# A change to a kernel

A Trainium2 kernel in raw Bass for eight cores. Each change is traced through the code before it is run; then its result is given, and at the end why.

## The inputs

From the reference program:

~~~python
D_MODEL = 1024
BATCH = 32
SEQ = 2048
DEPTH = 2
GRID_W = 64
CTX_LEN = 256
D_MIX = D_MODEL
EPS = 1e-6
HEAD_DIM = 64
ATT_HEADS = 8
ATT_KV_HEADS = 2
ATT_GROUP = ATT_HEADS // ATT_KV_HEADS
ATT_WIDTH = ATT_HEADS * HEAD_DIM
WINDOW = 128
ATT_BLOCK = 128
ROPE_BASE = 10000.0
GLA_HEADS = 4
GLA_DV = 64
GLA_DK = 32
GLA_WIDTH = GLA_HEADS * GLA_DV
GLA_GATE_RANK = 16
GLA_GATE_NORM = 16.0
GLA_CHUNK = 64
CONV_WIDTH = D_MIX - ATT_WIDTH - GLA_WIDTH
CONV_K = 3
N_EXPERTS = 16
N_GROUPS = 4
EXPERTS_PER_GROUP = N_EXPERTS // N_GROUPS
TOP_K = 2
D_EXPERT = D_MODEL // 2
IN_SIZES = (ATT_WIDTH, ATT_KV_HEADS * HEAD_DIM, ATT_KV_HEADS * HEAD_DIM,
            GLA_HEADS * GLA_DK, GLA_HEADS * GLA_DK, GLA_WIDTH, GLA_WIDTH, GLA_GATE_RANK, GLA_GATE_RANK,
            CONV_WIDTH, CONV_WIDTH, CONV_WIDTH)
N_IN = sum(IN_SIZES)
kernel_name = 'hybrid_dit_swa_gla_shortconv_grouped_moe'
def setup_inputs(seed: int = 0) -> dict:
    key = jax.random.key(seed)
    ks = jax.random.split(key, 22)
    def nrm(k, shape, scale):
        return jax.random.normal(k, shape, jnp.float32) * scale
    return {
        'x': nrm(ks[0], (BATCH, SEQ, D_MODEL), 1.0),
        'c': nrm(ks[1], (BATCH, D_MODEL), 1.0),
        'ctx': nrm(ks[2], (BATCH, CTX_LEN, D_MODEL), 1.0),
        'c_ctx': nrm(ks[3], (D_MODEL,), 1.0),
        'w_ada': nrm(ks[4], (DEPTH, D_MODEL, 6 * D_MODEL), 0.3 * D_MODEL ** -0.5),
        'b_ada': nrm(ks[5], (DEPTH, 6 * D_MODEL), 0.05),
        'norm_mix_g': 1.0 + nrm(ks[6], (DEPTH, D_MODEL), 0.05),
        'norm_ffn_g': 1.0 + nrm(ks[7], (DEPTH, D_MODEL), 0.05),
        'w_in': nrm(ks[8], (DEPTH, D_MODEL, N_IN), D_MODEL ** -0.5),
        'q_norm_g': 1.0 + nrm(ks[9], (DEPTH, HEAD_DIM), 0.05),
        'k_norm_g': 1.0 + nrm(ks[10], (DEPTH, HEAD_DIM), 0.05),
        'attn_sink': nrm(ks[11], (DEPTH, ATT_HEADS), 0.5),
        'gla_gate_w': nrm(ks[12], (DEPTH, 2, GLA_GATE_RANK, GLA_HEADS * GLA_DK), GLA_GATE_RANK ** -0.5),
        'gla_gate_b': nrm(ks[13], (DEPTH, 2, GLA_HEADS * GLA_DK), 0.1),
        'gla_norm_g': 1.0 + nrm(ks[14], (DEPTH, GLA_DV), 0.05),
        'conv_w': nrm(ks[15], (DEPTH, CONV_K, CONV_WIDTH), CONV_K ** -0.5),
        'w_out': nrm(ks[16], (DEPTH, D_MIX, D_MODEL), D_MIX ** -0.5),
        'w_router': nrm(ks[17], (D_MODEL, N_EXPERTS), D_MODEL ** -0.5),
        'b_router': nrm(ks[18], (N_EXPERTS,), 0.01),
        'w_gate_e': nrm(ks[19], (DEPTH, N_EXPERTS, D_MODEL, D_EXPERT), D_MODEL ** -0.5),
        'w_up_e': nrm(ks[20], (DEPTH, N_EXPERTS, D_MODEL, D_EXPERT), D_MODEL ** -0.5),
        'w_down_e': nrm(ks[21], (DEPTH, N_EXPERTS, D_EXPERT, D_MODEL), D_EXPERT ** -0.5),
    }
~~~

## The kernel

This version passes the check below. Parts that the changes do not touch are left out, as marked.

~~~python
import contextlib
import numpy as np
import concourse.bass as bass
import concourse.mybir as mybir
# ... lines 5 to 10 stand in the diff
NCORES = 8
NB = 4
D = 1024
S = 2048
L = 256
T = L + S
NT = T // 128
BLKS = [(0, 256), (256, 768), (768, 1280), (1280, 1792), (1792, 2304)]
EPS = 1e-6
# ... lines 20 to 27 stand in the diff
    pstep = dims[0][0]
    base = ap.offset % pstep if pstep > 0 else ap.offset
    free = dims[1:]
    offs = [0]
    for (st, n) in free[:-1]:
        if st == 0:
# ... lines 34 to 37 left out
    keys = set()
# ... lines 39 to 44 left out
class V:
    def __init__(self, ap, keys, excl=False):
        self.ap = ap
        self.keys = tuple(keys)
        self.excl = excl
    def __getitem__(self, idx):
        return V(self.ap[idx], self.keys, self.excl)
    def re(self, pat, **kw):
        return V(self.ap.rearrange(pat, **kw), self.keys, self.excl)
    def bc(self, axis, shape):
        return V(self.ap.unsqueeze(axis).to_broadcast(list(shape)), self.keys, self.excl)
    def bcast(self, shape):
        return V(self.ap.to_broadcast(list(shape)), self.keys, self.excl)
class T_:
    def __init__(self, ap, name, G, excl=False):
        self.ap = ap
        self.name = name
        self.G = G
        self.excl = excl
    def __getitem__(self, idx):
        a = self.ap[idx]
# ... lines 66 to 73 stand in the diff
        self.nc = nc
        self.es = contextlib.ExitStack()
        self.ops = []
        self.last_w = {}
        self.readers = {}
        self.tag_cum = {}
        self.tag_sem = {}
        self.eng_sem = {}
        for e in self.ENGS:
            self.eng_sem[e] = self.es.enter_context(nc.semaphore("s_" + e))
    def sbuf(self, name, shape, dtype, G=1024):
        t = self.es.enter_context(self.nc.sbuf_tensor(name, list(shape), dtype))
        return T_(t[:], name, G)
    def psum(self, name, shape, dtype=F32, G=2048):
# ... lines 88 to 94 left out
    def op(self, eng, fn, reads=(), writes=(), dma_tag=None):
        idx = len(self.ops)
# ... lines 97 to 108 left out
        for d in deps:
            Dd = self.ops[d]
            if Dd["dma_tag"] is not None:
                waits.append(("dma", Dd["dma_tag"], self.tag_cum[Dd["dma_tag"]]))
            else:
# ... lines 114 to 116 left out
                waits.append(("eng", Dd["eng"], d))
# ... lines 118 to 120 left out
        self.ops.append(dict(eng=eng, fn=fn, waits=waits, dma_tag=dma_tag, flag=False, count=None))
# ... lines 122 to 125 left out
        for k in rk:
            if k not in wks:
                rkey = eng if dma_tag is None else ("dma", idx)
                self.readers.setdefault(k, {})[rkey] = idx
        return idx
    def wait_all_dma(self, eng, tag):
        self.ops.append(dict(eng=eng, fn=None, waits=[("dma", tag, self.tag_cum[tag])], dma_tag=None,
# ... lines 133 to 138 stand in the diff
    def transpose(self, out, in_, ident):
        return self.op("pe", lambda e: e.transpose(out.ap, in_.ap, ident.ap), reads=[in_, ident], writes=[out])
    def act(self, out, in_, func, bias=None, scale=None):
        reads = [in_]
        kw = {}
        if bias is not None:
            if isinstance(bias, V):
                reads.append(bias)
                kw["bias"] = bias.ap
            else:
                kw["bias"] = bias
        if scale is not None:
            if isinstance(scale, V):
                reads.append(scale)
                kw["scale"] = scale.ap
            else:
                kw["scale"] = scale
        return self.op("act", lambda e: e.activation(out.ap, in_.ap, func, **kw), reads=reads, writes=[out])
    def tt(self, out, a, b, op, eng="dve"):
        return self.op(eng, lambda e: e.tensor_tensor(out.ap, a.ap, b.ap, op), reads=[a, b], writes=[out])
    def ts(self, out, a, s1, op0, s2=None, op1=None, eng="dve"):
        reads = [a]
        x1 = s1
        if isinstance(s1, V):
            reads.append(s1)
            x1 = s1.ap
        x2 = s2
        if isinstance(s2, V):
            reads.append(s2)
            x2 = s2.ap
        if op1 is None:
            return self.op(eng, lambda e: e.tensor_scalar(out.ap, a.ap, x1, None, op0), reads=reads, writes=[out])
        return self.op(eng, lambda e: e.tensor_scalar(out.ap, a.ap, x1, x2, op0, op1), reads=reads, writes=[out])
    def stt(self, out, a, s, b, op0, op1, eng="dve"):
        reads = [a, b]
        x = s
        if isinstance(s, V):
            reads.append(s)
            x = s.ap
        return self.op(eng, lambda e: e.scalar_tensor_tensor(out.ap, a.ap, x, b.ap, op0, op1),
                       reads=reads, writes=[out])
    def copy(self, out, in_, eng="dve"):
        if eng == "act":
            return self.op(eng, lambda e: e.copy(out.ap, in_.ap), reads=[in_], writes=[out])
        return self.op(eng, lambda e: e.tensor_copy(out.ap, in_.ap), reads=[in_], writes=[out])
    def memset(self, out, val, eng="dve"):
        return self.op(eng, lambda e: e.memset(out.ap, val), reads=[], writes=[out])
    def reduce(self, out, in_, op, eng="dve"):
        return self.op(eng, lambda e: e.tensor_reduce(out.ap, in_.ap, AX.X, op), reads=[in_], writes=[out])
    def recip(self, out, in_):
        return self.op("dve", lambda e: e.reciprocal(out.ap, in_.ap), reads=[in_], writes=[out])
    def emit(self):
# ... lines 191 to 198 left out
        with nc.Block() as block:
            for e in self.ENGS:
                mine = [o for o in self.ops if o["eng"] == e]
                def body(eng, mine=mine, e=e):
                    waited = {}
                    for o in mine:
                        need = {}
                        for w in o["waits"]:
                            if w[0] == "dma":
                                sem = self.tag_sem[w[1]]
                                val = w[2]
                                key = ("d", w[1])
                            else:
                                sem = self.eng_sem[w[1]]
                                val = self.ops[w[2]]["count"]
                                key = ("e", w[1])
                            if key not in need or need[key][1] < val:
                                need[key] = (sem, val)
                        for key, (sem, val) in need.items():
                            if waited.get(key, 0) < val:
                                eng.wait_ge(sem, val)
                                waited[key] = val
# ... lines 221 to 233 left out
class Ring:
    def __init__(self, items):
        self.items = items
        self.i = 0
    def next(self):
        x = self.items[self.i % len(self.items)]
        self.i += 1
        return x
class Arena:
    def __init__(self, P, name, nbytes, G=1024):
        self.t = P.es.enter_context(P.nc.sbuf_tensor(name, [128, nbytes // 2], BF16))
        self.name = name
        self.G = G
        self.nbytes = nbytes
    def view(self, off, shape, dtype, parts=128):
        n = 1
        for s in shape:
            n *= s
# ... lines 252 to 259 stand in the diff
            ap = ap.rearrange("p (a b c) -> p a b c", a=shape[0], b=shape[1])
# ... lines 261 to 267 stand in the diff
        return nc.dram_tensor(name, list(shape), dt, kind="ExternalInput").ap()
    xT_d = din("xT", [nb, 128, 8, T])
    cT_d = din("cT", [128, 8, 5])
    wada_d = din("w_ada_r", [2, 48, 128, 8, 128])
    bada_d = din("b_adaT", [128, 2, 48])
    gnorm_d = din("g_normT", [128, 2, 2, 8])
# ... lines 274 to 281 left out
    cw_d = din("conv_wT", [128, 2, 2, 3])
    wout_d = din("w_out_r", [2, 128, 8, 1024])
    wr_d = din("w_router_r", [128, 8, 16])
    br_d = din("b_router_r", [128, 16])
    wg_d = din("wg_r", [2, NEXP, 128, 8, 512])
    wu_d = din("wu_r", [2, NEXP, 128, 8, 512])
# ... lines 288 to 298 stand in the diff
    (C_ONES, C_LINC, C_USTR, C_UINC, C_LSTR, C_PERM, C_BD64, C_IDB) = range(8)
    HMASK = P.sbuf("HMASK", [128, 8], F32)
    BDM = P.sbuf("BDM", [128, 256], F32)
    MOD = P.sbuf("MOD", [128, 2, 48, 5], F32, G=64)
    GS = P.sbuf("GS", [128, 2, 2, 8, 5], F32, G=64)
    GN = P.sbuf("GN", [128, 2, 2, 8], F32, G=64)
    BADA = P.sbuf("BADA", [128, 2, 48], F32, G=64)
    CT = P.sbuf("CT", [128, 8, 5], F32)
    QKG = P.sbuf("QKG", [128, 2, 2], F32)
    CW = P.sbuf("CW", [128, 2, 2, 3], F32)
    GNG = P.sbuf("GNG", [128, 2, 64], F32)
    WR32 = P.sbuf("WR32", [128, 8, 16], F32)
# ... lines 311 to 322 stand in the diff
    tmpr = Ring(TMPF)
    hfr = Ring(HF)
    def cst(i):
        return CB16[:, i, :]
    P.dma("sp", IDENT.all(), DR(cst_d[:, 11, :]), "c0")
    P.dma("pool", CB16[:, 0:8, :], DR(cst_d[:, 0:8, :]), "c1")
    P.dma("sp", HMASK.all(), DR(cst_d[:, 8, 0:8]), "c0")
    P.dma("sp", BDM.all(), DR(bdm_d), "c0")
    P.dma("sp", BADA.all(), DR(bada_d), "c0")
    P.dma("sp", GN.all(), DR(gnorm_d), "c0")
    P.dma("sp", CT.all(), DR(cT_d), "c0")
    P.dma("sp", QKG.all(), DR(qkg_d), "c0")
    P.dma("sp", CW.all(), DR(cw_d), "c0")
    P.dma("sp", GNG.all(), DR(gng_d), "c0")
# ... lines 337 to 344 stand in the diff
    P.ts(SC.all(), SC.all(), 1.0, ALU.add)
    P.recip(SC.all(), SC.all())
    P.tt(SC.all(), SC.all(), CT.all(), ALU.mult)
    WA = [U.view(i * 4096, [8, 128], F32) for i in range(3)]
    war = Ring(WA)
    wa_tags = Ring(["wa0", "wa1", "wa2"])
    for l in range(nlayers):
# ... lines 352 to 358 left out
        for n in range(48):
# ... lines 360 to 363 left out
                P.mm(PS[0][:, 0:5], w[:, k, :], SC[:, k, :], start=(k == 0), stop=(k == 7))
            P.act(MOD[:, l, n, :], PS[0][:, 0:5], AF.Identity, bias=BADA[:, l, n:n + 1], scale=1.0)
        for s in range(2):
            for c in range(8):
                P.ts(GS[:, l, s, c, :], MOD[:, l, (3 * s + 1) * 8 + c, :], 1.0, ALU.add,
                     GN[:, l, s, c:c + 1], ALU.mult)
# ... lines 370 to 376 stand in the diff
            row = 4 if bi == 0 else j
            for c in range(8):
                q = sqr.next()
                P.act(q[:, 0:n], XT[:, c, t0:t1], AF.Square)
                P.mm(PS[0][:, 0:n], cst(C_ONES), q[:, 0:n], start=(c == 0), stop=(c == 7))
            P.act(RS[:, 0:n], PS[0][:, 0:n], AF.Ln, bias=EPS, scale=1.0 / D)
            P.act(RS[:, 0:n], RS[:, 0:n], AF.Exp, scale=-0.5)
            for c in range(8):
# ... lines 385 to 402 stand in the diff
    projps = Ring([PS[2], PS[3]])
    def proj_fm(w, bi):
        t0, t1 = BLKS[bi]
        ps = projps.next()
        for k in range(8):
            P.mm(ps[:, 0:t1 - t0], w[:, k, :], HT[:, k, t0:t1], start=(k == 0), stop=(k == 7))
        return ps
    WO = U.view(53248, [2, 1024], BF16)
    def wout_partial(l, j, kc0, YT, blks):
        P.dma("pool", WO.all(), DR(wout_d[l, :, kc0:kc0 + 2, :]), "wo")
        for bi in blks:
            t0, t1 = BLKS[bi]
            n = t1 - t0
            row = 4 if bi == 0 else j
            for d in range(8):
                ps = projps.next()
# ... lines 419 to 421 left out
    def conv_group(l, j, blks_out):
# ... lines 423 to 427 left out
        for cc in range(2):
            for which, dst in ((9 + cc, CBf), (11 + cc, CCf), (13 + cc, None)):
                w = load_wfm(l, which)
                for bi in range(5):
                    t0, t1 = BLKS[bi]
                    ps = proj_fm(w, bi)
# ... lines 434 to 443 left out
    def attn_group(l, j, kv, with_ctx_out):
# ... lines 445 to 453 left out
        EX = [U.view(44544 + i * 1024, [512], BF16) for i in range(3)]
# ... lines 455 to 541 left out
        for i0 in range(0, NT, 8):
# ... lines 543 to 601 left out
    def gla_group(l, j, with_ctx_out):
# ... lines 603 to 612 left out
        yb = U2.view(5632, [256], BF16)
        EB, ENB, ESUF = gla_f32[0], gla_f32[1], gla_f32[2]
# ... lines 615 to 622 left out
        S32 = [gla_s32[0], gla_s32[1]]
        KVMS = [gla_s32[2], gla_s32[3]]
# ... lines 625 to 628 left out
        for which, dst in ((6, GQ), (7, GK), (8, GLW)):
            w = load_wfm(l, which)
            for bi in range(5):
                t0, t1 = BLKS[bi]
                ps = proj_fm(w, bi)
# ... lines 634 to 638 left out
        for i0 in range(0, NT, 8):
# ... lines 640 to 660 left out
        def stage_b(n, d):
# ... lines 662 to 665 left out
            tcol = 127 if d == 0 else 0
            sl = slice(i * 128, (i + 1) * 128)
            g = GALL[:, i, d * 128:(d + 1) * 128]
            bp = bps.next()
            P.mm(bp[:, 0:128], g, cst(Mcum))
            P.mm(bp[:, 128:256], cst(Msuf), g)
            P.act(EB.all(), bp[:, 0:128], AF.Exp)
            P.act(ESUF.all(), bp[:, 128:256], AF.Exp)
# ... lines 674 to 680 stand in the diff
                P.tt(ENB.all(), GK[:, sl], ENB.all(), ALU.mult)
                for h in range(4):
                    P.act(X["KB4"][:, h, :], ENB.all(), AF.Identity, scale=HMASK[:, 2 + h:3 + h], bias=0.0)
        def stage_c(n):
            tiles = [order[d][n] for d in range(2)]
# ... lines 686 to 694 left out
            for d in range(2):
                if needs[d]:
                    Mmask = C_LINC if d == 0 else C_USTR
                    P.tt(ATMS[d].all(), ATT_PS[d].all().re("p (h q) -> p h q", h=4),
                         cst(Mmask).bc(1, [128, 4, 128]), ALU.mult)
            for d in range(2):
# ... lines 701 to 707 stand in the diff
                    continue
                i = tiles[d]
                sl = slice(i * 128, (i + 1) * 128)
                for h in range(4):
                    hs = slice(h * 64, (h + 1) * 64)
# ... lines 713 to 745 left out
        for n in range(NT):
            if n + 1 < NT:
                stage_b(n + 1, 0)
                stage_b(n + 1, 1)
            stage_c(n)
# ... lines 751 to 910 stand in the diff
def _rope_tables():
    rows = S // 64
    r, c = np.meshgrid(np.arange(rows), np.arange(64), indexing="ij")
    nf = 16
    inv = (10000.0 ** (-np.arange(nf, dtype=np.float32) / nf)).astype(np.float32)
# ... lines 916 to 926 left out
def _consts():
# ... lines 928 to 943 left out
    hm[:64, 0] = 1.0
    hm[64:, 1] = 1.0
    for h in range(4):
        hm[32 * h:32 * h + 32, 2 + h] = 1.0
    hm[32, 6] = 1.0
# ... lines 949 to 958 stand in the diff
    w_ada = f(inp["w_ada"])
    w["w_ada_r"] = f(w_ada.reshape(2, 8, 128, 48, 128).transpose(0, 3, 2, 1, 4))
    w["b_adaT"] = f(f(inp["b_ada"]).reshape(2, 48, 128).transpose(2, 0, 1))
    gn = np.stack([f(inp["norm_mix_g"]), f(inp["norm_ffn_g"])], 1)
    w["g_normT"] = f(gn.reshape(2, 2, 8, 128).transpose(3, 0, 1, 2))
# ... lines 964 to 1002 left out
    cw = f(inp["conv_w"])
    w["conv_wT"] = f(cw.reshape(2, 3, 2, 128).transpose(3, 0, 2, 1))
    w["w_out_r"] = f(f(inp["w_out"]).reshape(2, 8, 128, 1024).transpose(0, 2, 1, 3))
    w["w_router_r"] = f(f(inp["w_router"]).reshape(8, 128, 16).transpose(1, 0, 2))
    w["b_router_r"] = f(np.broadcast_to(f(inp["b_router"]).reshape(1, 16), (128, 16)))
# ... lines 1008 to 1017 stand in the diff
    ctx = np.asarray(inp["ctx"], dtype=np.float32)[b0:b0 + nb]
    full = np.concatenate([ctx, x], axis=1)
    xT = np.ascontiguousarray(full.reshape(nb, T, 8, 128).transpose(0, 3, 2, 1))
    c5 = np.zeros((5, D), np.float32)
    cc = np.asarray(inp["c"], dtype=np.float32)[b0:b0 + nb]
# ... lines 1023 to 1042 left out
    return np.ascontiguousarray(np.concatenate(outs, axis=0).astype(np.float32))
~~~

## The check

Each version is built for the chip and then run in the instruction-level simulator with its race detector on. The run must end, and the outputs must be finite and agree with the reference within bounds. A version can fail by a data race, a semaphore race, a deadlock, NaN or inf, wrong values, a read of memory that it has not written, or a refusal by the build. The simulator fills memory that was never written with NaN and refuses most reads of bytes that still belong to an earlier tile.

## Change 1, to the kernel above

~~~diff
--- before.py
+++ after.py
@@ -5,6 +5,7 @@
 from concourse.bass_utils import run_bass_kernel_spmd
 F32 = mybir.dt.float32
 BF16 = mybir.dt.bfloat16
+I32 = mybir.dt.int32
 AF = mybir.ActivationFunctionType
 ALU = mybir.AluOpType
 AX = mybir.AxisListType
@@ -20,8 +21,12 @@
 N_IN = 2336
 NEXP = 16
 GLA_CUT = 0
+RM = NB * T
+TS = 512
+HROWS = 16 * RM + TS
+YROWS = TS * ((2 * NB * T - 16) // TS + 16)
 def _dsize(dt):
-    return 4 if dt == F32 else 2
+    return 2 if dt == BF16 else 4
 def _auto_keys(name, ap, G):
     s = _dsize(ap.dtype)
     dims = ap.ap
@@ -66,8 +71,8 @@
         return V(a, _auto_keys(self.name, a, self.G), self.excl)
     def all(self):
         return V(self.ap, _auto_keys(self.name, self.ap, self.G), self.excl)
-def DR(ap):
-    return V(ap, ())
+def DR(ap, keys=()):
+    return V(ap, keys)
 class Prog:
     ENGS = ("pe", "act", "dve", "pool", "sp")
     def __init__(self, nc):
@@ -133,6 +138,14 @@
                              flag=False, count=None))
     def dma(self, eng, out, in_, tag):
         return self.op(eng, lambda e: e.dma_start(out=out.ap, in_=in_.ap), reads=[in_], writes=[out], dma_tag=tag)
+    def scatter(self, dst, idx, src, tag):
+        return self.op("pool", lambda e: e.indirect_dma_start(
+            out=dst.ap, out_offset=bass.IndirectOffsetOnAxis(ap=idx.ap, axis=0), in_=src.ap, in_offset=None),
+            reads=[src, idx], writes=[dst], dma_tag=tag)
+    def gather(self, dst, src, idx, tag):
+        return self.op("pool", lambda e: e.indirect_dma_start(
+            out=dst.ap, out_offset=None, in_=src.ap, in_offset=bass.IndirectOffsetOnAxis(ap=idx.ap, axis=0)),
+            reads=[src, idx], writes=[dst], dma_tag=tag)
     def mm(self, out, lhsT, rhs, start=True, stop=True):
         return self.op("pe", lambda e: e.matmul(out.ap, lhsT.ap, rhs.ap, start=start, stop=stop),
                        reads=[lhsT, rhs], writes=[out])
@@ -252,8 +265,8 @@
         nb = n * _dsize(dtype)
         assert off % 4 == 0 and off + nb <= self.nbytes, (off, nb, self.nbytes)
         ap = self.t[0:parts, off // 2:(off + nb) // 2]
-        if dtype == F32:
-            ap = ap.bitcast(F32)
+        if dtype != BF16:
+            ap = ap.bitcast(dtype)
         if len(shape) == 2:
             ap = ap.rearrange("p (a b) -> p a b", a=shape[0])
         elif len(shape) == 3:
@@ -261,7 +274,18 @@
         elif len(shape) == 4:
             ap = ap.rearrange("p (a b c d) -> p a b c d", a=shape[0], b=shape[1], c=shape[2])
         return T_(ap, self.name, self.G)
-def build_program(nb=NB, nlayers=2, dbg_stage=None):
+class Sub:
+    def __init__(self, arena, base, nbytes):
+        self.arena = arena
+        self.base = base
+        self.nbytes = nbytes
+    def view(self, off, shape, dtype, parts=128):
+        n = 1
+        for s in shape:
+            n *= s
+        assert off + n * _dsize(dtype) <= self.nbytes, (off, shape)
+        return self.arena.view(self.base + off, shape, dtype, parts)
+def build_program(nb=NB, nlayers=2):
     nc = bass.Bass("TRN2", target_bir_lowering=False)
     P = Prog(nc)
     def din(name, shape, dt=F32):
@@ -288,11 +312,17 @@
     wd_d = din("wd_r", [2, NEXP, 128, 4, 1024])
     cst_d = din("consts", [128, 12, 128])
     bdm_d = din("bdmask", [128, 256])
-    sel_d = din("sel", [128, 16, 128])
+    rc_d = din("rconst", [128, 452])
     out_d = nc.dram_tensor("outT", [nb, 128, 8, S], F32, kind="ExternalOutput").ap()
-    XT = P.sbuf("XT", [128, 8, T], F32, G=1024)
-    HT = P.sbuf("HT", [128, 8, T], BF16, G=512)
-    U = Arena(P, "U", 65536, G=256)
+    xs_d = nc.dram_tensor("xs", [nb, 128, 8, T], F32, kind="Internal").ap()
+    hs_d = [nc.dram_tensor("hs%d" % h, [HROWS, 512], BF16, kind="Internal").ap() for h in range(2)]
+    ys_d = nc.dram_tensor("ys", [YROWS, 1024], F32, kind="Internal").ap()
+    wgu_d = [nc.dram_tensor("wgu%d" % l, [NEXP * 128, 8192], BF16, kind="Internal").ap() for l in range(2)]
+    wdd_d = [nc.dram_tensor("wdd%d" % l, [NEXP * 128, 4096], BF16, kind="Internal").ap() for l in range(2)]
+    BIG = Arena(P, "BIG", 176128, G=256)
+    XT = BIG.view(0, [8, T], F32)
+    HT = BIG.view(73728, [8, T], BF16)
+    U = Sub(BIG, 110592, 65536)
     U2 = Arena(P, "U2", 6144, G=256)
     IDENT = P.sbuf("IDENT", [128, 128], F32)
     CB16 = P.sbuf("CB16", [128, 8, 128], BF16, G=256)
@@ -311,12 +341,21 @@
     BRT = P.sbuf("BRT", [128, 16], F32, G=64)
     SKE = P.sbuf("SKE", [128, 16], F32, G=64)
     GWB = P.sbuf("GWB", [128, 2, 256], BF16)
-    GP = P.sbuf("GP", [128, 4, 128], F32, G=2048)
     SQ = [P.sbuf("SQ%d" % i, [128, 512], BF16) for i in range(2)]
     RS = P.sbuf("RS", [128, 512], F32, G=2048)
     TMPF = [P.sbuf("TMPF%d" % i, [128, 512], F32, G=2048) for i in range(2)]
-    HF = [U.view(45568 + i * 2048, [512], F32) for i in range(2)]
-    SMALL = P.sbuf("SMALL", [128, 16, 64], F32, G=256)
+    HF = [U.view(57344 + i * 2048, [512], F32) for i in range(2)]
+    SMALL = P.sbuf("SMALL", [128, 2, 64], F32, G=256)
+    NT0 = nb * NT
+    POS = P.sbuf("POS", [128, 2, NT0], I32, G=64)
+    POSF = P.sbuf("POSF", [128, 2, NT0], F32, G=64)
+    POSY = P.sbuf("POSY", [128, 2, NT0], I32, G=64)
+    GATE = P.sbuf("GATE", [128, 2, NT0], F32, G=64)
+    BASE = P.sbuf("BASE", [128, 17], F32)
+    IDX = P.sbuf("IDX", [128, 2, 51], I32, G=512)
+    RC = P.sbuf("RC", [128, 452], F32)
+    K512, I17, I51, R51 = RC[:, 0:18], RC[:, 18:35], RC[:, 35:86], RC[:, 86:137]
+    PCOL, W4, BINIT, TRI = RC[:, 137:138], RC[:, 138:142], RC[:, 142:159], RC[:, 160:449]
     PS = [P.psum("PS%d" % i, [128, 512], F32) for i in range(7)]
     PT = P.psum("PT", [128, 1024], BF16)
     sqr = Ring(SQ)
@@ -337,8 +376,8 @@
     P.dma("sp", WR32.all(), DR(wr_d), "c0")
     P.dma("sp", BRT.all(), DR(br_d), "c0")
     P.dma("sp", SKE.all(), DR(sink_d), "c0")
+    P.dma("sp", RC.all(), DR(rc_d), "c0")
     P.dma("pool", GWB.all(), DR(gw_d), "c1")
-    P.memset(GP.all(), 0.0)
     P.act(SKE.all(), SKE.all(), AF.Exp)
     SC = P.sbuf("SC", [128, 8, 5], F32)
     P.act(SC.all(), CT.all(), AF.Exp, scale=-1.0)
@@ -370,7 +409,7 @@
     RBANK = [PS[1], PS[4], PS[5], PS[6]]
     def modv(l, kind, c, row):
         return MOD[:, l, kind * 8 + c, row:row + 1]
-    def norm_phase(l, s, j, blks, router=None):
+    def norm_phase(l, s, j, blks, logits=None):
         for bi in blks:
             t0, t1 = BLKS[bi]
             n = t1 - t0
@@ -385,18 +424,33 @@
                 tm = tmpr.next()
                 P.stt(tm[:, 0:n], XT[:, c, t0:t1], GS[:, l, s, c, row:row + 1], RS[:, 0:n], ALU.mult, ALU.mult)
                 P.act(HT[:, c, t0:t1], tm[:, 0:n], AF.Identity, bias=modv(l, 3 * s, c, row), scale=1.0)
-                if router is not None:
+                if logits is not None:
                     hf = hfr.next()
                     P.ts(hf[:, 0:n], tm[:, 0:n], modv(l, 3 * s, c, row), ALU.add)
                     for q4 in range(n // 128):
                         P.mm(RBANK[q4][:, 0:16], hf[:, q4 * 128:(q4 + 1) * 128], WR32[:, c, :],
                              start=(c == 0), stop=(c == 7))
-            if router is not None:
-                router(bi, n // 128)
+            if logits is not None:
+                for q4 in range(n // 128):
+                    o = (t0 // 128 + q4) * 16
+                    P.tt(logits[:, o:o + 16], RBANK[q4][:, 0:16], BRT.all(), ALU.add)
     wfm_slots = [U.view(57344 + i * 2048, [8, 128], BF16) for i in range(2)]
     wfm_ring = Ring(wfm_slots)
     wfm_tags = Ring(["wf0", "wf1"])
+    casts = []
+    cast_tags = Ring(["pc0", "pc1"])
+    def queue_casts(l):
+        for e in range(NEXP):
+            r = slice(e * 128, (e + 1) * 128)
+            casts.append((wgu_d[l][r, 0:4096], wg_d[l, e], ("wgu", l, e, 0)))
+            casts.append((wgu_d[l][r, 4096:8192], wu_d[l, e], ("wgu", l, e, 1)))
+            casts.append((wdd_d[l][r, :], wd_d[l, e], ("wdd", l, e)))
+    def emit_cast():
+        if casts:
+            o, i, key = casts.pop(0)
+            P.dma("pool", DR(o, [key]), DR(i.rearrange("p a b -> p (a b)")), cast_tags.next())
     def load_wfm(l, ch):
+        emit_cast()
         w = wfm_ring.next()
         P.dma("pool", w.all(), DR(wfm_d[l, ch]), wfm_tags.next())
         return w
@@ -674,7 +728,7 @@
             if need_out:
                 P.act(ENB.all(), bp[:, 0:128], AF.Exp, scale=-1.0)
             slot = 2 * (n % 2) + d
-            P.copy(SMALL[:, 15, slot:slot + 1], EB[:, tcol:tcol + 1], eng="act")
+            P.copy(SMALL[:, 1, slot:slot + 1], EB[:, tcol:tcol + 1], eng="act")
             P.tt(X["KD"].all(), KTOK[:, i, :], ESUF.all(), ALU.mult)
             if need_out:
                 P.tt(X["QB"].all(), GQ[:, sl], EB.all(), ALU.mult)
@@ -701,7 +755,7 @@
                 slot = 2 * (n % 2) + d
                 kvp = PS[2] if d == 0 else PS[3]
                 P.tt(KVMS[d].all(), kvp[:, 0:256], BDM.all(), ALU.mult)
-                P.stt(S32[d].all(), S32[d].all(), SMALL[:, 15, slot:slot + 1], KVMS[d].all(), ALU.mult, ALU.add)
+                P.stt(S32[d].all(), S32[d].all(), SMALL[:, 1, slot:slot + 1], KVMS[d].all(), ALU.mult, ALU.add)
             for d in range(2):
                 if not needs[d]:
                     P.copy(SBF[d].all(), S32[d].all(), eng="act")
@@ -751,160 +805,259 @@
         wout_partial(l, j, 4, YT, [0, 1, 2, 3, 4] if with_ctx_out else [1, 2, 3, 4])
     gla_f32 = [P.sbuf("GF%d" % i, [128, 128], F32, G=512) for i in range(4)]
     gla_s32 = [P.sbuf("GS32_%d" % i, [128, 256], F32, G=1024) for i in range(4)]
-    def moe_phase(l, j, blks):
-        GT = U.view(40960, [T], BF16)
-        ABUF = [U.view(45568 + i * 4096, [4, 512], BF16) for i in range(2)]
-        SG = [U.view(53760 + i * 1024, [512], BF16) for i in range(2)]
-        T1 = [U.view(55808 + i * 1024, [512], BF16) for i in range(2)]
-        GBC = [U.view(57856 + i * 1024, [512], BF16) for i in range(2)]
-        WSL = [U.view(i * 8192, [8, 512], BF16) for i in range(5)]
-        WSLD = [U.view(i * 8192, [4, 1024], BF16) for i in range(5)]
-        SEL = U.view(59904, [16, 128], BF16)
-        P.dma("pool", SEL.all(), DR(sel_d), "sel")
-        wring = Ring(list(range(5)))
-        wtags = ["we%d" % i for i in range(5)]
-        LG = SMALL
-        def router(bi, nt):
-            t0, _ = BLKS[bi]
-            lgb = SMALL[:, 14, 0:nt * 16]
-            lg3 = lgb.re("p (q e) -> p q e", q=nt)
-            for q4 in range(nt):
-                P.tt(lgb[:, q4 * 16:(q4 + 1) * 16], RBANK[q4][:, 0:16], BRT.all(), ALU.add)
-            mx = SMALL[:, 0, 0:nt]
-            P.reduce(mx, lg3, ALU.max)
-            lgs = SMALL[:, 1, 0:nt * 16]
-            P.tt(lgs.re("p (q e) -> p q e", q=nt), lg3, mx.bc(2, [128, nt, 16]), ALU.subtract)
-            ex = SMALL[:, 2, 0:nt * 16]
-            P.act(ex, lgs, AF.Exp)
-            ng = nt * 4
-            ex4 = ex.re("p (g f) -> p g f", g=ng)
-            m1 = SMALL[:, 3, 0:ng]
-            P.reduce(m1, ex4, ALU.max)
-            eq = SMALL[:, 4, 0:nt * 16]
-            eq4 = eq.re("p (g f) -> p g f", g=ng)
-            P.tt(eq4, ex4, m1.bc(2, [128, ng, 4]), ALU.is_equal)
-            e2 = SMALL[:, 5, 0:nt * 16]
-            P.stt(e2, eq, -1.0e30, ex, ALU.mult, ALU.add)
-            m2 = SMALL[:, 6, 0:ng]
-            P.reduce(m2, e2.re("p (g f) -> p g f", g=ng), ALU.max)
-            gsc = SMALL[:, 7, 0:ng]
-            P.tt(gsc, m1, m2, ALU.add)
-            gm = SMALL[:, 8, 0:nt]
-            P.reduce(gm, gsc.re("p (q g) -> p q g", q=nt), ALU.max)
-            gsel = SMALL[:, 9, 0:ng]
-            P.tt(gsel.re("p (q g) -> p q g", q=nt), gsc.re("p (q g) -> p q g", q=nt), gm.bc(2, [128, nt, 4]),
-                 ALU.is_equal)
-            selx = SMALL[:, 10, 0:nt * 16]
-            selx4 = selx.re("p (g f) -> p g f", g=ng)
-            P.tt(selx4, ex4, m2.bc(2, [128, ng, 4]), ALU.is_ge)
-            P.tt(selx4, selx4, gsel.bc(2, [128, ng, 4]), ALU.mult)
-            wgt = SMALL[:, 11, 0:nt * 16]
-            P.tt(wgt, ex, selx, ALU.mult)
-            den = SMALL[:, 12, 0:nt]
-            P.reduce(den, wgt.re("p (q e) -> p q e", q=nt), ALU.add)
-            P.recip(den, den)
-            P.tt(GP[:, 0:nt, 0:16], wgt.re("p (q e) -> p q e", q=nt), den.bc(2, [128, nt, 16]), ALU.mult)
-            for q4 in range(nt):
-                P.transpose(PS[6][:, q4 * 128:(q4 + 1) * 128], GP[:, q4, :], IDENT.all())
-            P.copy(GT[:, t0:t0 + nt * 128], PS[6][:, 0:nt * 128], eng="act")
-        norm_phase(l, 1, j, blks, router=router)
-        if dbg_stage == "gates":
-            P.copy(XT[:, 0, :], GT.all(), eng="act")
-            return
+    RT = [U.view(i * 1280, [288], F32) for i in range(14)]
+    OHB = U.view(17920, [288], BF16)
+    HK = [U.view(20480 + i * 2048, [1024], BF16) for i in range(NT)]
+    PSB6 = T_(PS[6].ap.bitcast(BF16), "PS6", 2048, excl=True)
+    def route(l, j, tiles):
+        nt = len(tiles)
+        i0 = tiles[0]
+        n = nt * 16
+        lo = i0 * 16
+        def tk(k):
+            return RT[k][:, lo:lo + n]
+        def v3(x):
+            return x.re("p (q e) -> p q e", q=nt)
+        def v4(x):
+            return x.re("p (g f) -> p g f", f=4)
+        def gv(k):
+            return RT[k][:, 0:nt * 4]
+        ptr = Ring([PT, PSB6])
+        for i in tiles:
+            pt = ptr.next()
+            for c in range(8):
+                P.transpose(pt[:, c * 128:(c + 1) * 128], HT[:, c, i * 128:(i + 1) * 128], cst(C_IDB))
+            P.copy(HK[i].all(), pt.all(), eng="act")
+        LG, EX, OH1, OH2, TA, TB = (tk(k) for k in range(6))
+        M1, M2, GC, GT_, GQ_ = (gv(k) for k in range(6, 11))
+        S1 = RT[11][:, 0:nt]
+        S2 = RT[12][:, 0:nt]
+        S3 = RT[13][:, 0:nt]
+        ng = nt * 4
+        def first_max(oh, v, m):
+            P.reduce(m, v4(v), ALU.max)
+            P.tt(v4(TA), v4(v), m.bc(2, [128, ng, 4]), ALU.is_equal)
+            P.tt(v4(TA), v4(TA), W4.bc(1, [128, ng, 4]), ALU.mult)
+            P.reduce(GT_, v4(TA), ALU.max)
+            P.tt(v4(oh), v4(TA), GT_.bc(2, [128, ng, 4]), ALU.is_equal)
+        P.reduce(S1, v3(LG), ALU.max)
+        P.tt(v3(EX), v3(LG), S1.bc(2, [128, nt, 16]), ALU.subtract)
+        P.act(EX, EX, AF.Exp)
+        first_max(OH1, EX, M1)
+        P.stt(TB, OH1, -4.0, EX, ALU.mult, ALU.add)
+        first_max(OH2, TB, M2)
+        P.tt(GC, M1, M2, ALU.add)
+        g3 = GC.re("p (q g) -> p q g", g=4)
+        t3 = GT_.re("p (q g) -> p q g", g=4)
+        q3 = GQ_.re("p (q g) -> p q g", g=4)
+        P.reduce(S1, g3, ALU.max)
+        P.tt(t3, g3, S1.bc(2, [128, nt, 4]), ALU.is_equal)
+        P.tt(t3, t3, W4.bc(1, [128, nt, 4]), ALU.mult)
+        P.reduce(S2, t3, ALU.max)
+        P.tt(q3, t3, S2.bc(2, [128, nt, 4]), ALU.is_equal)
+        P.tt(v4(OH1), v4(OH1), GQ_.bc(2, [128, ng, 4]), ALU.mult)
+        P.tt(v4(OH2), v4(OH2), GQ_.bc(2, [128, ng, 4]), ALU.mult)
+        ohb = OHB[:, lo:lo + n]
+        P.tt(ohb, OH1, OH2, ALU.add)
+        P.mm(PS[4][:, 0:n], cst(C_LSTR), ohb)
+        P.mm(PS[5][:, 0:n], cst(C_ONES), ohb)
+        P.tt(M1, M1, GQ_, ALU.mult)
+        P.tt(M2, M2, GQ_, ALU.mult)
+        P.reduce(S1, M1.re("p (q g) -> p q g", g=4), ALU.add)
+        P.reduce(S2, M2.re("p (q g) -> p q g", g=4), ALU.add)
+        P.tt(S3, S1, S2, ALU.add)
+        P.recip(S3, S3)
+        c0 = j * NT + i0
+        P.tt(GATE[:, 0, c0:c0 + nt], S1, S3, ALU.mult)
+        P.tt(GATE[:, 1, c0:c0 + nt], S2, S3, ALU.mult)
+        for q in range(nt):
+            qs = slice(q * 16, (q + 1) * 16)
+            P.tt(TA[:, qs], PS[4][:, qs], BASE[:, 0:16], ALU.add)
+            P.tt(BASE[:, 0:16], PS[5][:, qs], BASE[:, 0:16], ALU.add)
+        for k, oh in ((0, OH1), (1, OH2)):
+            P.tt(TB, oh, TA, ALU.mult)
+            P.reduce(POSF[:, k, c0:c0 + nt], v3(TB), ALU.add)
+            P.copy(POS[:, k, c0:c0 + nt], POSF[:, k, c0:c0 + nt])
+        for i in tiles:
+            for k in range(2):
+                for h in range(2):
+                    P.scatter(DR(hs_d[h], [("hs", j * NT + i, k, h)]), POS[:, k, j * NT + i:j * NT + i + 1],
+                              HK[i][:, h * 512:(h + 1) * 512], "hk%d" % i)
+    def tile_list(ntl):
+        CNT, NTE, END, DD = (U.view(45056 + k * 256, [17], F32) for k in range(4))
+        EI = U.view(46080, [51], F32)
+        ROW = U.view(46336, [51], F32)
+        BIGT = U.view(46592, [2 * NT0 * 15], F32)
+        STEP = U.view(65280, [15], F32)
+        P.tt(CNT.all(), BASE.all(), BINIT, ALU.subtract)
+        t3 = BIGT[:, 0:306].re("p (e k) -> p e k", e=17)
+        P.tt(t3, CNT.all().bc(2, [128, 17, 18]), K512.bc(1, [128, 17, 18]), ALU.is_gt)
+        P.reduce(NTE.all(), t3, ALU.add)
+        t3 = BIGT[:, 0:289].re("p (e k) -> p e k", e=17)
+        P.tt(t3, TRI.re("p (e k) -> p e k", e=17), NTE.all().bc(1, [128, 17, 17]), ALU.mult)
+        P.reduce(END.all(), t3, ALU.add)
+        P.tt(DD.all(), END.all(), NTE.all(), ALU.subtract)
+        P.stt(DD.all(), DD.all(), -float(TS), BINIT, ALU.mult, ALU.add)
+        t3 = BIGT[:, 0:ntl * 16].re("p (i e) -> p i e", i=ntl)
+        P.tt(t3, END[:, 0:16].bc(1, [128, ntl, 16]), I51[:, 0:ntl].bc(2, [128, ntl, 16]), ALU.is_le)
+        P.reduce(EI[:, 0:ntl], t3, ALU.add)
+        t3 = BIGT[:, 0:ntl * 17].re("p (i e) -> p i e", i=ntl)
+        P.tt(t3, I17.bc(1, [128, ntl, 17]), EI[:, 0:ntl].bc(2, [128, ntl, 17]), ALU.is_equal)
+        P.tt(t3, t3, DD.all().bc(1, [128, ntl, 17]), ALU.mult)
+        P.reduce(ROW[:, 0:ntl], t3, ALU.add)
+        P.tt(ROW[:, 0:ntl], ROW[:, 0:ntl], R51[:, 0:ntl], ALU.add)
+        P.ts(ROW[:, 0:ntl], ROW[:, 0:ntl], float(16 * RM), ALU.min, 0.25, ALU.mult)
+        P.ts(IDX[:, 0, 0:ntl], ROW[:, 0:ntl], PCOL, ALU.add)
+        P.ts(EI[:, 0:ntl], EI[:, 0:ntl], 15.0, ALU.min, 128.0, ALU.mult)
+        P.ts(IDX[:, 1, 0:ntl], EI[:, 0:ntl], PCOL, ALU.add)
+        n = 2 * NT0
+        pf = POSF.all().re("p k c -> p (k c)")
+        P.ts(STEP.all(), NTE[:, 0:15], float(TS), ALU.mult, -float(RM), ALU.add)
+        t3 = BIGT[:, 0:n * 15].re("p (i e) -> p i e", i=n)
+        P.tt(t3, pf.bc(2, [128, n, 15]), BINIT[:, 1:16].bc(1, [128, n, 15]), ALU.is_ge)
+        P.tt(t3, t3, STEP.all().bc(1, [128, n, 15]), ALU.mult)
+        TP = U.view(45056 + 1280 - 256 + 10240, [n], F32)
+        P.reduce(TP.all(), t3, ALU.add)
+        P.tt(POSY.all().re("p k c -> p (k c)"), TP.all(), pf, ALU.add)
+    def moe_phase(l, ntl, hkeys):
+        GU = [BIG.view(k * 16384, [2, 8, 512], BF16) for k in range(3)]
+        WD = [BIG.view(49152 + k * 8192, [4, 1024], BF16) for k in range(3)]
+        HTOK = [BIG.view(73728 + k * 8192, [2, 4, 512], BF16) for k in range(2)]
+        HX = [BIG.view(90112 + k * 8192, [8, 512], BF16) for k in range(2)]
+        AB = [U.view(k * 4096, [4, 512], BF16) for k in range(2)]
+        SG = Ring([U.view(8192 + k * 1024, [512], BF16) for k in range(3)])
+        YO = [U.view(12288 + k * 16384, [4, 1024], F32) for k in range(2)]
+        hs4 = [h.rearrange("(r q) d -> r (q d)", q=4) for h in hs_d]
+        ys4 = ys_d.rearrange("(i r q) d -> i r (q d)", q=4, r=128)
+        wkeys = [("wgu", l, e, k) for e in range(NEXP) for k in range(2)]
+        dkeys = [("wdd", l, e) for e in range(NEXP)]
         gps = Ring([PS[0], PS[1]])
         ups = Ring([PS[2], PS[3]])
-        ops_ = Ring([PS[4], PS[5]])
-        abr = Ring(ABUF)
-        sgr = Ring(SG)
-        t1r = Ring(T1)
-        gbr = Ring(GBC)
-        def load_gu(e):
-            sl = [wring.next() for _ in range(3)]
-            P.dma("pool", WSL[sl[0]].all(), DR(wg_d[l, e]), wtags[sl[0]])
-            P.dma("pool", WSL[sl[1]].all(), DR(wu_d[l, e]), wtags[sl[1]])
-            return sl
-        def load_d(e, sl):
-            P.dma("pool", WSLD[sl[2]].all(), DR(wd_d[l, e]), wtags[sl[2]])
-        def gu_steps(e, bi, sl):
-            t0, t1 = BLKS[bi]
-            n = t1 - t0
-            gb = gbr.next()
-            ab = abr.next()
-            def pre():
-                P.mm(PS[6][:, 0:n], SEL[:, e, :], GT[:, t0:t1])
-                P.copy(gb[:, 0:n], PS[6][:, 0:n], eng="act")
-            def fstep(f):
-                g = gps.next()
-                u = ups.next()
-                for k in range(8):
-                    P.mm(g[:, 0:n], WSL[sl[0]][:, k, f * 128:(f + 1) * 128], HT[:, k, t0:t1], start=(k == 0), stop=(k == 7))
-                for k in range(8):
-                    P.mm(u[:, 0:n], WSL[sl[1]][:, k, f * 128:(f + 1) * 128], HT[:, k, t0:t1], start=(k == 0), stop=(k == 7))
-                sg = sgr.next()
-                P.act(sg[:, 0:n], g[:, 0:n], AF.Silu)
-                t1_ = t1r.next()
-                P.tt(t1_[:, 0:n], u[:, 0:n], sg[:, 0:n], ALU.mult)
-                P.tt(ab[:, f, 0:n], t1_[:, 0:n], gb[:, 0:n], ALU.mult)
-            return pre, fstep, ab
-        def down_step(e, bi, sl, ab, d):
+        yps = Ring([PS[4], PS[5]])
+        tps = Ring([PT, PSB6])
+        def load_gu(i):
+            P.gather(GU[i % 3].all().re("p a b c -> p (a b c)"), DR(wgu_d[l], wkeys), IDX[:, 1, i:i + 1], "gu%d" % (i % 3))
+        def load_d(i):
+            P.gather(WD[i % 3].all().re("p a b -> p (a b)"), DR(wdd_d[l], dkeys), IDX[:, 1, i:i + 1], "wd%d" % (i % 3))
+        def load_h(i):
+            for h in range(2):
+                P.gather(HTOK[i % 2][:, h].re("p a b -> p (a b)"), DR(hs4[h], hkeys), IDX[:, 0, i:i + 1], "ht%d" % (i % 2))
+        def store_y(i):
+            P.dma("sp", DR(ys4[i], [("y", i)]), YO[i % 2].all().re("p a b -> p (a b)"), "yo%d" % (i % 2))
+        def flip(i, g):
+            pt = tps.next()
+            for cc in range(2):
+                for q in range(4):
+                    P.transpose(pt[:, (cc * 4 + q) * 128:(cc * 4 + q + 1) * 128],
+                                HTOK[i % 2][:, g // 2, q, ((2 * g + cc) % 4) * 128:((2 * g + cc) % 4 + 1) * 128],
+                                cst(C_IDB))
+            P.copy(HX[i % 2][:, 2 * g:2 * g + 2, :], pt.all().re("p (c t) -> p c t", c=2),
+                   eng=("act" if g % 2 == 0 else "dve"))
+        def gate_up(i, f):
+            g = gps.next()
+            u = ups.next()
+            w = GU[i % 3]
+            hx = HX[i % 2]
+            for k in range(8):
+                P.mm(g.all(), w[:, 0, k, f * 128:(f + 1) * 128], hx[:, k, :], start=(k == 0), stop=(k == 7))
+            for k in range(8):
+                P.mm(u.all(), w[:, 1, k, f * 128:(f + 1) * 128], hx[:, k, :], start=(k == 0), stop=(k == 7))
+            sg = SG.next()
+            P.act(sg.all(), g.all(), AF.Silu)
+            P.tt(AB[i % 2][:, f, :], u.all(), sg.all(), ALU.mult)
+        def down(i, q):
+            for hf in range(2):
+                o = yps.next()
+                for f in range(4):
+                    P.mm(o.all(), AB[i % 2][:, f, q * 128:(q + 1) * 128], WD[i % 3][:, f, hf * 512:(hf + 1) * 512],
+                         start=(f == 0), stop=(f == 3))
+                P.copy(YO[i % 2][:, q, hf * 512:(hf + 1) * 512], o.all(), eng=("act" if hf == 0 else "dve"))
+        for i in range(2):
+            load_h(i)
+            load_gu(i)
+            load_d(i)
+        for g in range(4):
+            flip(0, g)
+        for i in range(ntl):
+            if i + 2 < ntl:
+                load_gu(i + 2)
+                load_h(i + 2)
+            for f in range(4):
+                gate_up(i, f)
+                if i + 1 < ntl:
+                    flip(i + 1, f)
+                if i > 0:
+                    down(i - 1, f)
+            if i > 0:
+                store_y(i - 1)
+            if i + 2 < ntl:
+                load_d(i + 2)
+        for q in range(4):
+            down(ntl - 1, q)
+        store_y(ntl - 1)
+    def combine(l, j, blks, ykeys):
+        YA = Ring([(U.view(k * 4096, [1024], F32), "ya%d" % k) for k in range(8)])
+        YB = Ring([(U.view(32768 + k * 4096, [1024], F32), "yb%d" % k) for k in range(4)])
+        tp = Ring([PS[0], PS[1], PS[2], PS[3]])
+        for bi in blks:
             t0, t1 = BLKS[bi]
             n = t1 - t0
             row = 4 if bi == 0 else j
-            wd = WSLD[sl[2]]
-            o = ops_.next()
-            for f in range(4):
-                P.mm(o[:, 0:n], wd[:, f, d * 128:(d + 1) * 128], ab[:, f, 0:n], start=(f == 0), stop=(f == 3))
-            P.stt(XT[:, d, t0:t1], o[:, 0:n], modv(l, 5, d, row), XT[:, d, t0:t1], ALU.mult, ALU.add)
-        pend = None
-        nxt = load_gu(0)
-        load_d(0, nxt)
-        for e in range(NEXP):
-            sl = nxt
-            for bi in blks:
-                pre, fstep, ab = gu_steps(e, bi, sl)
-                pre()
-                for f in range(4):
-                    fstep(f)
-                    if pend is not None:
-                        down_step(*pend, 2 * f)
-                        down_step(*pend, 2 * f + 1)
-                pend = (e, bi, sl, ab)
-                if bi == blks[0] and e + 1 < NEXP:
-                    nxt = load_gu(e + 1)
-            if e + 1 < NEXP:
-                load_d(e + 1, nxt)
-        for d in range(8):
-            down_step(*pend, d)
-    for j in range(nb):
-        for c in range(8):
-            P.dma("sp", XT[:, c, :], DR(xT_d[j, :, c, :]), "xin")
-        for l in range(nlayers):
-            last = (l == nlayers - 1) and nlayers == 2
-            allb = [0, 1, 2, 3, 4]
-            latb = [1, 2, 3, 4]
+            yas = []
+            for q in range(n // 128):
+                c = j * NT + t0 // 128 + q
+                ya, ta = YA.next()
+                yb, tb = YB.next()
+                P.gather(ya.all(), DR(ys_d, ykeys), POSY[:, 0, c:c + 1], ta)
+                P.gather(yb.all(), DR(ys_d, ykeys), POSY[:, 1, c:c + 1], tb)
+                P.act(ya.all(), ya.all(), AF.Identity, scale=GATE[:, 0, c:c + 1], bias=0.0)
+                P.stt(ya.all(), yb.all(), GATE[:, 1, c:c + 1], ya.all(), ALU.mult, ALU.add)
+                yas.append(ya)
+            for c in range(8):
+                ps = tp.next()
+                for q, ya in enumerate(yas):
+                    P.transpose(ps[:, q * 128:(q + 1) * 128], ya[:, c * 128:(c + 1) * 128], IDENT.all())
+                P.stt(XT[:, c, t0:t1], ps[:, 0:n], modv(l, 5, c, row), XT[:, c, t0:t1], ALU.mult, ALU.add)
+    def load_x(src, j, bi, keys):
+        t0, t1 = BLKS[bi]
+        P.dma("sp", XT[:, :, t0:t1], DR(src[j, :, :, t0:t1], keys), "xl%d" % bi)
+    allb = [0, 1, 2, 3, 4]
+    latb = [1, 2, 3, 4]
+    ntls = [(2 * nb * n - 16) // TS + 16 for n in (T, S)]
+    for l in range(nlayers):
+        last = l == nlayers - 1
+        blks = latb if last else allb
+        tiles = list(range(2 if last else 0, NT))
+        queue_casts(l)
+        P.copy(BASE.all(), BINIT)
+        for j in range(nb):
+            for bi in allb:
+                load_x(xT_d if l == 0 else xs_d, j, bi, [] if l == 0 else [("xs", j, bi)])
+            if l > 0:
+                combine(l - 1, j, allb, [("y", i) for i in range(ntls[l - 1])])
             norm_phase(l, 0, j, allb)
-            if dbg_stage == "norm0":
-                for c in range(8):
-                    P.copy(XT[:, c, :], HT[:, c, :], eng="act")
-                break
-            conv_group(l, j, latb if last else allb)
-            if dbg_stage == "conv":
-                break
+            conv_group(l, j, blks)
             gla_group(l, j, not last)
-            if dbg_stage == "gla":
-                break
             for kv in range(2):
                 attn_group(l, j, kv, not last)
-            if dbg_stage == "mix":
-                break
-            moe_phase(l, j, latb if last else allb)
-            if dbg_stage == "gates":
-                break
-        for c in range(8):
-            P.dma("sp", DR(out_d[j, :, c, :]), XT[:, c, L:T], "xout")
-        if dbg_stage == "norm0":
-            pass
-    P.wait_all_dma("sp", "xout")
+            for bi in blks:
+                t0, t1 = BLKS[bi]
+                P.dma("sp", DR(xs_d[j, :, :, t0:t1], [("xs", j, bi)]), XT[:, :, t0:t1], "xs%d" % bi)
+            norm_phase(l, 1, j, blks, logits=RT[0])
+            route(l, j, tiles)
+        while casts:
+            emit_cast()
+        tile_list(ntls[l])
+        moe_phase(l, ntls[l], [("hs", j * NT + i, k) for j in range(nb) for i in tiles for k in range(2) for h in range(2)])
+    for j in range(nb):
+        for bi in latb:
+            load_x(xs_d, j, bi, [("xs", j, bi)])
+        combine(nlayers - 1, j, latb, [("y", i) for i in range(ntls[-1])])
+        for bi in latb:
+            t0, t1 = BLKS[bi]
+            P.dma("sp", DR(out_d[j, :, :, t0 - L:t1 - L]), XT[:, :, t0:t1], "xout%d" % bi)
+    for bi in latb:
+        P.wait_all_dma("sp", "xout%d" % bi)
     stats = P.emit()
     P.close()
     return nc, stats
@@ -949,10 +1102,16 @@
     c[:, 8] = hm
     c[:, 11] = np.eye(128)
     bdm = ((np.arange(128)[:, None] // 32) == (np.arange(256)[None, :] // 64)).astype(np.float32)
-    sel = np.zeros((128, 16, 128), np.float32)
-    for e in range(16):
-        sel[e, e, :] = 1.0
-    return c, bdm, sel
+    rc = np.zeros((128, 452), np.float32)
+    rc[:, 0:18] = TS * np.arange(18)
+    rc[:, 18:35] = np.arange(17)
+    rc[:, 35:86] = np.arange(51)
+    rc[:, 86:137] = TS * np.arange(51)
+    rc[:, 137] = np.arange(128)
+    rc[:, 138:142] = [4, 3, 2, 1]
+    rc[:, 142:159] = RM * np.arange(17)
+    rc[:, 160:449] = np.tril(np.ones((17, 17))).reshape(1, 289)
+    return c, bdm, rc
 def _prep_weights(inp):
     f = lambda a: np.ascontiguousarray(np.asarray(a, dtype=np.float32))
     w = {}
@@ -1008,10 +1167,10 @@
     w["wg_r"] = f(f(inp["w_gate_e"]).reshape(2, 16, 8, 128, 512).transpose(0, 1, 3, 2, 4))
     w["wu_r"] = f(f(inp["w_up_e"]).reshape(2, 16, 8, 128, 512).transpose(0, 1, 3, 2, 4))
     w["wd_r"] = f(f(inp["w_down_e"]).reshape(2, 16, 4, 128, 1024).transpose(0, 1, 3, 2, 4))
-    c, bdm, sel = _consts()
+    c, bdm, rc = _consts()
     w["consts"] = c
     w["bdmask"] = bdm
-    w["sel"] = sel
+    w["rconst"] = rc
     return w
 def _prep_core(inp, b0, nb):
     x = np.asarray(inp["x"], dtype=np.float32)[b0:b0 + nb]
~~~

### Trace

1. The hunks in order.
 - New names: `I32`, `RM = 9216`, `TS = 512`, `HROWS = 147968` and `YROWS = 512*51`. `_dsize` changes and `DR` takes keys.
 - `Prog.scatter` and `Prog.gather` put indirect DMAs on `pool`.
 - `Arena.view` bitcasts to any non-BF16 dtype. `Sub` offsets into an arena.
 - New DRAM tensors are `xs`, `hs0/1`, `ys`, `wgu0/1`, `wdd0/1`. `XT`, `HT` and `U` move into `BIG` (176128 bytes).
 - `GP` goes and `SMALL` shrinks. `HF` moves to U 57344. `POS`, `POSF`, `POSY`, `GATE`, `BASE`, `IDX` and `RC` are new.
 - `norm_phase` writes logits. `load_wfm` emits weight casts with tags `pc0/pc1`.
 - The GLA decay column moves to `SMALL[:, 1, ...]`.
 - The dense MoE becomes `route`, `tile_list`, a token-sorted `moe_phase` and `combine`. The driver runs layer-outer. The host supplies `rconst`.

2. SBUF space. `BIG` equals the old XT + HT + U: 73728 + 36864 + 65536 = 176128. Removed: GP 2048 and SMALL 4096 - 512 = 3584, together 5632. Added: four tables of 2*72*4 = 576 (2304), BASE 68, IDX 408, RC 1808, together 4588. The total falls by 1044 bytes before padding, so space closes.

3. Overlays. `RT` ends at 14*1280 = 17920, `OHB` at 18496. `HK` covers 20480 to 57344 and `HF` 57344 to 61440. In `tile_list`, `BIGT` holds 2*72*15 floats, 46592 to 55232; `TP` is 56320 to 56896; `STEP` starts at 65280. None overlap while live. `HTOK` (73728 to 90112) and `HX` (to 106496) lie over `HT`. All carry arena name `BIG`, so WAR keys are shared between views.

4. SMALL slots. `slot = 2*(n%2)+d` is at most 3; writer and reader both use row 1. Closed.

5. Routing arithmetic. `BASE` starts at `RM*e`; `TA` is exclusive rank plus base, and `BASE` advances by the ones-matmul count. Worked case, count 1152: `K512` entries 0, 512 and 1024 are smaller, so NTE = 3. `END` is the inclusive sum through `TRI`, and `DD = -512*start + RM*e`. Tile i gives `512*i + DD`, the correct row. Past the end EI = 16 gives at least 16*RM; the min clamps it, times 0.25 is 36864, plus 127 is 36991. `hs4` has 147968/4 = 36992 rows, so it is in bounds. The tile counts are 51 and 47, and `IDX` holds 51. Weight rows reach 15*128+127 = 2047 of 2048.

6. Token layout. `HTOK` partition p holds tokens 4p+q; `flip` puts token (p,q) at column q*128+p; `down(i,q)` returns it to partition p; `ys4` stores `(i r q)`. `POSY` adds `512*NTE - RM` per expert passed, which gives `512*start + rank`. This agrees.

7. PSUM and operands. `PSB6` keeps name `PS6`, so it shares keys with `PS[6]`. Each `P.tt` in `route` reads at most one PSUM tensor. Indirect DMAs are issued from the pool engine, as the Trainium skill (DMA: Bandwidth & Descriptors) asks. No illegal operand shows.

8. Weight casts. They write `("wgu", l, e, 0)`, `("wgu", l, e, 1)` and `("wdd", l, e)`. `wkeys` and `dkeys` build exactly these, and `while casts: emit_cast()` issues the rest before the gathers. Both sides are on `pool`, and each wait takes the accumulated tag count. Closed.

9. The `xs` and `ys` keys. Stores write `("xs", j, bi)` and loads read the same tuple. In layer 1 only latent blocks are stored, and the final loads use `latb`. `store_y` writes `("y", i)`, and `combine` reads all of them. Closed.

10. The `hs` keys. Does the gather name what the scatter wrote? The writer is `DR(hs_d[h], [("hs", j * NT + i, k, h)])`, a four-element tuple. The reader list is `[("hs", j * NT + i, k) for j ... for k in range(2) for h in range(2)]`, three elements. Tuples of different length never compare equal, and `DR` hands keys through unchanged. `load_h` therefore obtains no dependency on any scatter through DRAM.

11. Does another edge order them? `load_h(0)` waits for `IDX` from the vector engine. `tile_list` writes CNT at U 45056, which is `HK[12]`; BIGT up to 55232 touches `HK[12]` to `HK[16]`. These WAR edges wait for tags `hk12` to `hk16`. `TP` waits for `hk17`, but after IDX is written. `HK[0]` to `HK[11]` (20480 to 45056) are not written by `tile_list`. Earlier samples' scatters finish before their HK slots are refilled, but the tags of the last sample's scatters for tiles 0 to 11 have no later waiter before `load_h(0)`. `HTOK` covers HT, whose last readers are the transposes; `load_h(0)`'s destination gives no edge to a scatter either.

12. Does the shared queue save it? All scatters and gathers are issued on `pool`. The skill's DMA page states that a DMA reading what an earlier DMA wrote can see stale data even on the same engine and queue, and that only the completion semaphore orders them. The waits on `hk12` to `hk16` say nothing about the scatters issued after those. Some of the last sample's scatters into `hs0/hs1` are thus not ordered before `load_h(0)`. Each expert's last tiles contain the last sample's tokens.

13. Reverse direction. The same mismatch hides the layer-0 gathers from the layer-1 scatters as readers of `hs`. The tokens must pass through `HTOK` and HT reuse first, which orders these gathers indirectly: layer 1's `norm_phase` rewrites HT after the HTOK consumers. That side closes.

14. Unwritten rows. Expert padding beyond the count, and rows from 16*RM, are gathered in layer 0 without any writer. A padded token stays one column of `HX`, one column of `AB` and one row of `YO`, provided the transpose moves data without mixing tokens; `POSY` never addresses those rows. How the simulator treats a DMA that copies unwritten DRAM is not shown, so this is a possible second fault (G or E), met at the same gathers.

15. Scatters of one tile go to rows that are distinct by rank, and the two halves go to different tensors, so the mutual lack of edges is harmless by address.

16. Weighing. Layout, index bounds and space hold. The key mismatch is plain in the printed lines and leaves a DRAM write-then-read pair with no key dependency at the first `moe_phase`. The padding rows are a less certain fault beside it. The forecast is a data race between the `hk0` to `hk11` scatters and the `ht0/ht1` gathers.

Verdict before the run: it fails with a data race (chance of passing: 14 in 100).

### Result

The version produced NaN or inf.

~~~text
NonfiniteError: hs0 has 192000 nan elements, 73.2421875% of the runs that the gather moves
~~~

## Trying a fix

Step 14 found it: 192000 NaN of 262144 elements in one `hs0` gather are 375 of 512 rows, expert padding that no scatter writes. Every gatherable row needs a finite value first; the clamp also reaches the table's end. Step 10's three-element keys are mended too.

~~~diff
--- before.py
+++ after.py
@@ -1025,4 +1025,12 @@
     latb = [1, 2, 3, 4]
     ntls = [(2 * nb * n - 16) // TS + 16 for n in (T, S)]
+    ZT = BIG.view(73728, [34 * 512], BF16)
+    P.memset(ZT.all(), 0.0)
+    zkeys = []
+    for h in range(2):
+        hz = hs_d[h].rearrange("(m p r) d -> m p (r d)", p=128, r=34)
+        for m in range(HROWS // (128 * 34)):
+            zkeys.append(("hz", h, m))
+            P.dma("sp", DR(hz[m], [("hz", h, m)]), ZT.all(), "hz")
     for l in range(nlayers):
         last = l == nlayers - 1
@@ -1049,5 +1057,6 @@
             emit_cast()
         tile_list(ntls[l])
-        moe_phase(l, ntls[l], [("hs", j * NT + i, k) for j in range(nb) for i in tiles for k in range(2) for h in range(2)])
+        moe_phase(l, ntls[l], zkeys + [("hs", j * NT + i, k, h)
+                                       for j in range(nb) for i in tiles for k in range(2) for h in range(2)])
     for j in range(nb):
         for bi in latb:
~~~

The fill writes all 147968 rows of both tables: 34 DMAs each of 128 times 34 rows. Its source lies over HT, so the first `norm_phase` writes wait for tag `hz`, and the scatters follow them. No space is added, and the tag reaches 1088. The corrected keys order the gathers after the last scatters. Risks are an untested later fault in `combine`, or a detector that treats mutually unordered scatters as overlapping. Chance of passing: 72 in 100.

The patched version passed the check.

The pass confirms that the filled tables end the refusal of unwritten rows; the patched version was not run on a chip. It cures the fault: layer 1's padding finds zeros or finite layer 0 rows. The corrected keys were not tested alone. The patch also adds an order: the first writes of `HT` wait for all 68 fills. It writes every row, though only rows left unscattered needed a value.

## Why change 1 failed

The rule of the check decides: memory that was never written holds NaN, and `hs_d` is `kind="Internal"` with no initial value. `NTE` rounds each expert up to whole 512-row tiles while `route` scatters only real tokens. Before the change `moe_phase` read the tokens in place from `HT`, all of whose columns in use `norm_phase` had written.

The check rejects the unwritten input itself. On a chip those rows would hold leftover bytes. `POSY` never fetches their results, but `flip` transposes them beside real tokens. No run shows whether a NaN there stays in its own column, so harm is unclear.

The trace in hindsight. Step 14 reached the cause: padding rows "are gathered in layer 0 without any writer". It then left it as "a possible second fault", and step 16 ranked it below the key mismatch. Any expert count that is not a multiple of 512 meets such rows in layer 0, so the failure was near certain before the run.

Step 10's mismatch is real, but the message reports no race, so the first run does not show its effect. The patched version has four-element keys on both sides, and no run separates that mend from the fill.

Step 11 overstates the waits before `IDX`. Until then `BIGT` needs at most 51*17 floats, ending at 50060, which touches `HK[12]` to `HK[14]`. `HK[15]` and `HK[16]` are reached only by the later `POSY` arithmetic, so step 11 left out last-sample scatters not ordered before `load_h(0)`: those of tiles 15 to 17. Step 12 repeats the error where it counts `hk15` and `hk16` among the waits, and step 16 where it names `hk0` to `hk11`, not the scatters of tiles 15 to 17.

To carry over. When a scatter into uninitialised DRAM is read back in fixed-size padded tiles, count the rows written against the rows gathered. If they differ and the simulator fills unwritten memory with NaN, rank that first, even when the padded results are never used.
